# A change to a kernel

A Trainium2 kernel in raw Bass. Each change is traced through the code before it is run; then its result is given, and at the end why.

## The inputs

From the reference program:

~~~python
D_MODEL = 2048
BATCH = 1
SEQ = 512
DEPTH = 1
MIX_WIDTH = D_MODEL
MLSTM_WIDTH = MIX_WIDTH // 2
ATTN_WIDTH = MIX_WIDTH - MLSTM_WIDTH
MLSTM_HEADS = 4
MLSTM_HEAD_DIM = MLSTM_WIDTH // MLSTM_HEADS
MLSTM_CHUNK = 128
CONV_WIDTH = 5
ATTN_HEAD_DIM = 128
ATTN_HEADS = ATTN_WIDTH // ATTN_HEAD_DIM
ATTN_KV_HEADS = 2
ATTN_KV_WIDTH = ATTN_KV_HEADS * ATTN_HEAD_DIM
WINDOW = 128
ATTN_BLOCK = 128
ROPE_THETA = 10000.0
D_FF = -(-(8 * D_MODEL) // (3 * 256)) * 256
N_GATES = 4 * MLSTM_HEADS
IN_PROJ = 4 * MLSTM_WIDTH + N_GATES + ATTN_WIDTH + 2 * ATTN_KV_WIDTH
EPS = 1e-6
NEG_INF = -1e30
kernel_name = 'hymba_mlstm_swa_adaln_block'
_drawn_inputs = setup_inputs
def setup_inputs(seed: int = 0) -> dict:
    key = jax.random.key(seed)
    ks = jax.random.split(key, 20)
    f32 = jnp.float32
    s_d = D_MODEL ** -0.5
    x = jax.random.normal(ks[0], (BATCH, SEQ, D_MODEL), f32)
    c = jax.random.normal(ks[1], (BATCH, D_MODEL), f32)
    positions = (jnp.arange(SEQ, dtype=jnp.int32)[None, :]
                 + jax.random.randint(ks[2], (BATCH, 1), 0, 4096, dtype=jnp.int32))
    w_ada = jax.random.normal(ks[3], (DEPTH, D_MODEL, 6 * D_MODEL), f32) * s_d
    b_ada = 0.02 * jax.random.normal(ks[4], (DEPTH, 6 * D_MODEL), f32)
    g_norm1 = 1.0 + 0.02 * jax.random.normal(ks[5], (DEPTH, D_MODEL), f32)
    g_norm2 = 1.0 + 0.02 * jax.random.normal(ks[6], (DEPTH, D_MODEL), f32)
    w_in = jax.random.normal(ks[7], (DEPTH, D_MODEL, IN_PROJ), f32) * s_d
    f_bias = jnp.linspace(3.0, 6.0, MLSTM_HEADS, dtype=f32)
    zero_b = jnp.zeros((MLSTM_HEADS,), f32)
    base = jnp.concatenate([zero_b, f_bias, zero_b, f_bias])
    b_gates = base[None, :] + 0.1 * jax.random.normal(ks[8], (DEPTH, N_GATES), f32)
    w_conv = jax.random.normal(ks[9], (DEPTH, CONV_WIDTH, 2 * MLSTM_WIDTH), f32) * (CONV_WIDTH ** -0.5)
    b_conv = 0.02 * jax.random.normal(ks[10], (DEPTH, 2 * MLSTM_WIDTH), f32)
    g_mlstm_out = 1.0 + 0.02 * jax.random.normal(ks[11], (DEPTH, MLSTM_WIDTH), f32)
    sink = 0.5 * jax.random.normal(ks[12], (DEPTH, ATTN_HEADS), f32)
    g_attn_out = 1.0 + 0.02 * jax.random.normal(ks[13], (DEPTH, ATTN_WIDTH), f32)
    w_out = jax.random.normal(ks[14], (DEPTH, MIX_WIDTH, D_MODEL), f32) * (MIX_WIDTH ** -0.5)
    w_gate = jax.random.normal(ks[15], (DEPTH, D_MODEL, D_FF), f32) * s_d
    w_up = jax.random.normal(ks[16], (DEPTH, D_MODEL, D_FF), f32) * s_d
    w_down = jax.random.normal(ks[17], (DEPTH, D_FF, D_MODEL), f32) * (D_FF ** -0.5)
    g_final = 1.0 + 0.02 * jax.random.normal(ks[18], (D_MODEL,), f32)
    return {'x': x, 'c': c, 'positions': positions, 'w_ada': w_ada, 'b_ada': b_ada,
            'g_norm1': g_norm1, 'g_norm2': g_norm2, 'w_in': w_in, 'b_gates': b_gates,
            'w_conv': w_conv, 'b_conv': b_conv, 'g_mlstm_out': g_mlstm_out, 'sink': sink,
            'g_attn_out': g_attn_out, 'w_out': w_out, 'w_gate': w_gate, 'w_up': w_up,
            'w_down': w_down, 'g_final': g_final}
def setup_inputs(seed=0):
    import zlib
    import numpy as np
    out = dict(_drawn_inputs(seed))
    spreads = {}
    factors = {'g_norm1': 8.0,
     'g_norm2': 4.296,
     'b_conv': 8.0,
     'g_mlstm_out': 8.0,
     'sink': 8.0,
     'g_attn_out': 6.919,
     'g_final': 2.819}
    for name, (base, spread) in spreads.items():
        noise = np.random.default_rng([zlib.crc32(name.encode()), seed]).standard_normal(out[name].shape)
        drawn = base * np.exp(spread * noise) if base else spread * noise
        out[name] = __import__('jax').numpy.asarray(drawn.astype(out[name].dtype))
    for name, factor in factors.items():
        out[name] = (out[name] * factor).astype(out[name].dtype)
    return out
~~~

## The kernel

This version passes the check below. Parts that the changes do not touch are left out, as marked.

~~~python
from contextlib import ExitStack
import numpy as np
import concourse.bass as bass
from concourse import mybir
F32 = mybir.dt.float32
F32R = mybir.dt.float32r
I32 = mybir.dt.int32
ALU = mybir.AluOpType
ACT = mybir.ActivationFunctionType
AX = mybir.AxisListType
P = 128
D = 2048
S = 512
KT = D // P
# ... lines 15 to 25 left out
EPS = 1e-6
# ... lines 27 to 41 left out
class Chain:
    def __init__(self, eng, sem):
        self.eng, self.sem, self.base, self.n = eng, sem, 0, 0
    def link(self, ins):
        ins.then_inc(self.sem, 1)
        self.n += 1
        self.eng.wait_ge(self.sem, self.base + self.n)
# ... lines 49 to 54 left out
def program(nc, x, c, positions, w_ada, b_ada, g1, g2, w_in, b_gates, w_conv, b_conv, gm, sink, ga,
            w_out, w_gate, w_up, w_down, gf, rope_inv, out):
    ctx = ExitStack()
    with ctx:
# ... lines 59 to 78 left out
        ones = sb("ones", [P, P])
        cols = sb("cols", [P, C_END])
        modp = sb("modp", [P, 12, KT])
        mod = sb("mod", [P, 6, KT])
        csil = sb("csil", [P, KT])
# ... lines 84 to 94 left out
        ssq, rsx, halfneg, dd, rr, mv, ve, rs, st6 = (
# ... lines 96 to 102 left out
        araw = [sb(f"araw{i}", [P, D]) for i in range(2)]
        acc = sb("acc", [P, D])
        big = top[0]
        top[0] += 2 * KT * S * 4
        (h_hi, h_lo), _ = region(big, [("h_hi", [P, KT, S], F32R), ("h_lo", [P, KT, S], F32R)])
        (o_hi, o_lo), _ = region(big, [("o_hi", [P, KT, S], F32R), ("o_lo", [P, KT, S], F32R)])
        (f_hi, f_lo), _ = region(big, [("f_hi", [P, KT, S], F32R), ("f_lo", [P, KT, S], F32R)])
        (yout, gfb), _ = region(big, [("yout", [P, TB, D], F32), ("gfb", [P, D], F32)])
# ... lines 111 to 117 left out
        (xnT, xst0, xst1, hf), end0 = region(mix, [
            ("xnT", [P, KT, S], F32), ("xst0", [P, D], F32), ("xst1", [P, D], F32), ("hf", [P, 2, S], F32)])
        xst = [xst0, xst1]
        (stg, posi, ang, kf, ar2, junk), _ = region(big, [
            ("stg", [P, 3, P], F32), ("posi", [P, S], I32), ("ang", [P, S], F32), ("kf", [P, S], F32),
            ("ar2", [P, S], F32), ("junk", [P, D], F32)])
# ... lines 124 to 131 left out
        (xT, xs0, xs1, sqt, ssum), end3 = region(mix, [
            ("xT", [P, KT, S], F32), ("xs0", [P, TB, S], F32), ("xs1", [P, TB, S], F32),
            ("sqt", [P, 2, S], F32), ("ssum", [P, S], F32)])
        (ht, hu), _ = region(mix + size([P, KT, S]), [("ht", [P, 2, S], F32), ("hu", [P, 2, S], F32)])
        (sqd,), _ = region(mix + size([P, KT, S]), [("sqd", [P, 4, S], F32)])
# ... lines 137 to 141 left out
        ps = [ctx.enter_context(nc.psum_tensor(f"ps{i}", [P, S], F32)) for i in range(8)]
        def sem(name):
            return ctx.enter_context(nc.semaphore(name))
        const_ld, x_ld, masks_ok, cst_T, cst_ok = map(sem, ["const_ld", "x_ld", "masks_ok", "cst_T", "cst_ok"])
        x_ld = [x_ld, sem("x_ld1")]
        ssq_ok, ms_ok, rsx_ok, xn_ok, xT_ps, xT_sb = map(
            sem, ["ssq_ok", "ms_ok", "rsx_ok", "xn_ok", "xT_ps", "xT_sb"])
        silu_sig, silu_ok, trig_in, trig_ok = map(sem, ["silu_sig", "silu_ok", "trig_in", "trig_ok"])
        ada_ld = [sem(f"ada_ld{i}") for i in range(4)]
        ada_acc, ada_sum, modp_ok, mod_ok = map(sem, ["ada_acc", "ada_sum", "modp_ok", "mod_ok"])
        hhi_ok, hlo_ok = map(sem, ["hhi_ok", "hlo_ok"])
        w_ld = [sem("w_ld0"), sem("w_ld1")]
        whi_ok, wlo_ok, w_used = map(sem, ["whi_ok", "wlo_ok", "w_used"])
        gate_sb, gate_sel, gate_rows, gate_exp, gate_ln, arow_ok, gcol_ps, gcol_sb, em_ok = map(
            sem, ["gate_sb", "gate_sel", "gate_rows", "gate_exp", "gate_ln", "arow_ok", "gcol_ps",
                  "gcol_sb", "em_ok"])
        proj_sb, conv_pre, conv_sig, conv_ok, vtr_ps, v_ok = map(
            sem, ["proj_sb", "conv_pre", "conv_sig", "conv_ok", "vtr_ps", "v_ok"])
        sel_ok, bc_ps, bc_sb, md_ok, s_ps, e_ok, p_ok, num_ps, num_used = map(
            sem, ["sel_ok", "bc_ps", "bc_sb", "md_ok", "s_ps", "e_ok", "p_ok", "num_ps", "num_used"])
        var_ok, rs_ok, hn_ok, ht_ps, mT_ok = map(sem, ["var_ok", "rs_ok", "hn_ok", "ht_ps", "mT_ok"])
        rot_ok, rope_ok = map(sem, ["rot_ok", "rope_ok"])
        as_ps, nm_ok, ex_ok, es_ok, pt_ps, pt_sb, pv_ps, ao_ok = map(
            sem, ["as_ps", "nm_ok", "ex_ok", "es_ok", "pt_ps", "pt_sb", "pv_ps", "ao_ok"])
        assq_ok, ams_ok, ars_ok, aon_ok, at_ps, ohi_ok, olo_ok, mhi_ok, mlo_ok = map(
            sem, ["assq_ok", "ams_ok", "ars_ok", "aon_ok", "at_ps", "ohi_ok", "olo_ok", "mhi_ok", "mlo_ok"])
# ... lines 168 to 175 stand in the diff
        yt_ps, y_sb, gf_ld, y_ok, y_okb, y_out = map(sem, ["yt_ps", "y_sb", "gf_ld", "y_ok", "y_okb", "y_out"])
        dve_chain, pool_chain = map(sem, ["dve_chain", "pool_chain"])
        NB = 45
        NC_, ND = 16, 132
        HALF0 = [(0, 0), (0, 1), (1, 0), (1, 1)]
        ROPE = [convin[:, i, 2:2 + S] for i in range(4)] + [sigo[:, i, :] for i in range(2)] + \
               [qk[:, i, :] for i in range(4)]
        QH, KG = ROPE[2:], ROPE[:2]
        UNITS = [(n, h) for h in range(AH) for n in range(TB)]
        M_FROM = 6
        EARLY = 4
        SUM1, SUM2 = KT - 3, KT - 1
        SPLIT_AT = (8, 13)
        def C_BANK(u):
            return 4 * ((u + 1) % 2)
        def blocks(n):
            return [k for k in (n - 1, n, n + 1) if 0 <= k < TB]
# ... lines 193 to 198 left out
        def _(sp):
# ... lines 200 to 212 left out
            def ada_src(q, kt):
                return w_ada[0, kt * P:(kt + 1) * P, q * D:(q + 1) * D]
# ... lines 215 to 246 left out
            body(0, lambda g: slice(g * 1024, g * 1024 + 256), slice(2 * D, 3 * D), 0, start=1)
            with sp.Fori(1, HEADS) as h:
                body(h, lambda g: bass.ds(h * 256 + g * 1024, 256), bass.ds(h * D + 2 * D, D), 0)
            tail = [COL_AK, COL_AQ, COL_AV, COL_AQ + 256]
            body(4, lambda g: slice(tail[g], tail[g] + 256), slice(2 * D, 3 * D), 8)
            for j in range(5):
                if j < 4:
                    w_slot((1 + j) % 2, 41 + j, slice(COL_AQ + 512 + (j // 2) * 256, COL_AQ + 768 + (j // 2) * 256), j % 2)
                for i in range(2 if j else 0):
                    ada_slot(i, 40 + 2 * (j - 1) + i, slice(3 * D, 4 * D), 8 + 2 * (j - 1) + i)
# ... lines 257 to 263 left out
            for v in range(NC_):
                u, ks = v // 4, v % 4
                v_load(v % 2, v, w_out, slice(ks * 512, ks * 512 + 512), slice(u * 512, u * 512 + 512))
                ada_slot(v % 2, 48 + v, slice((4 + v // 8) * D, (5 + v // 8) * D), 8 + v % 8)
                if ks == (2 if u else 3):
                    if u < 2:
                        sp.wait_ge(at_ps, 8)
                    else:
                        sp.wait_ge(ct_ps, u - 1)
# ... lines 273 to 286 left out
            dn(NC_ + 8 + 12 * (NCH - 1), slice((NCH - 1) * CH, NCH * CH))
            sp.wait_ge(v_used, 4 * 144)
# ... lines 289 to 297 left out
        def _(pool):
# ... lines 299 to 307 left out
            pool.memset(ones[:], 1.0).then_inc(masks_ok, 1)
# ... lines 309 to 317 left out
            def body(h, mixing, steps=8, last=NB):
                for j in range(steps):
                    if not isinstance(h, int) or 3 + 8 * h + j < last:
                        lo(3 + 8 * h + j, (1 + j) % 2)
                    if mixing and j == 4:
                        pool.wait_ge(var_ok, h)
                        pool.tensor_tensor(rs, ve, halfneg, ALU.pow).then_inc(rs_ok, 1)
# ... lines 325 to 335 left out
            def vlo(v):
                pool.wait_ge(vhi_ok, v + 1)
                pool.tensor_tensor(wlo[v % 2][:], wraw[v % 2][:], whi[v % 2][:].bitcast(F32), ALU.subtract)\
                    .then_inc(wlo_ok, 1)
            for v in range(3):
                vlo(v)
            pool.wait_ge(ams_ok, 1)
            pool.tensor_tensor(rs, ve, halfneg, ALU.pow).then_inc(ars_ok, 1)
            vlo(3)
            def add_squares(sq0, ss0, count):
                for n in range(count):
                    pool.wait_ge(sq_ok, sq0 + n + 1)
                    if n == 0:
                        pool.tensor_copy(ssum[:], sqt[:, 0, :]).then_inc(ssum_ok, 1)
                    else:
                        pool.wait_ge(ssum_ok, ss0 + n)
                        pool.tensor_tensor(ssum[:], ssum[:], sqt[:, n % 2, :], ALU.add).then_inc(ssum_ok, 1)
            add_squares(0, 0, SUM1)
            pool.wait_ge(n_ms, 1)
            pool.tensor_tensor(rs, ve, halfneg, ALU.pow).then_inc(n_rs, 1)
            add_squares(KT, SUM1, SUM2)
            pool.wait_ge(n_ms, 2)
            pool.tensor_tensor(rs, ve, halfneg, ALU.pow).then_inc(n_rs, 1)
        @block.scalar
        def _(act):
            A = nc.scalar.activation
            act.wait_ge(cst_ok, 1)
            A(tiny[:, 40:56], cols[:, C_C:C_C + 16], ACT.Sigmoid).then_inc(silu_sig, 1)
            for tb in range(TB):
# ... lines 365 to 367 left out
                A(junk[:], xst[tb % 2][:], ACT.Square, accum_out=ssq[:, tb:tb + 1]).then_inc(ssq_ok, 1)
                for q in range(4):
                    act.wait_ge(xT_ps, 4 * tb + q + 1)
                    A(xnT[:, 4 * q:4 * q + 4, tb * P:(tb + 1) * P],
                      ps[q % 2][:].rearrange("p (k t) -> p k t", k=4), ACT.Copy).then_inc(xT_sb, 1)
            act.wait_ge(trig_in, 1)
            A(sinT[:], ang[:], ACT.Sin, scale=invf[:, 1:2]).then_inc(trig_ok, 1)
            A(ar2[:], ang[:], ACT.Abs).then_inc(trig_ok, 1)
            act.wait_ge(trig_ok, 2)
            A(cosT[:], ar2[:], ACT.Sin, scale=-1.0, bias=halfpi).then_inc(trig_ok, 1)
            def hi(s, par, cnt):
                act.wait_ge(w_ld[par], 16 * cnt)
                A(whi[par][:], wraw[par][:], ACT.Copy).then_inc(whi_ok, 1)
# ... lines 381 to 384 left out
            for kt in range(KT):
                A(h_hi[:, kt, :], xnT[:, kt, :], ACT.Identity, scale=mod[:, 1, kt:kt + 1],
                  bias=mod[:, 0, kt:kt + 1]).then_inc(hhi_ok, 1)
            act.wait_ge(w_used, 2)
            hi(2, 0, 2)
            def gates():
                act.wait_ge(gate_rows, 1)
                A(az[:], az[:], ACT.Sigmoid).then_inc(gate_exp, 1)
                act.wait_ge(gate_exp, 1)
                A(az[:], az[:], ACT.Ln).then_inc(gate_ln, 1)
            def exp_minus_m():
                act.wait_ge(gcol_sb, 1)
                A(acol[:, 10 * GR:14 * GR], acol[:, 10 * GR:14 * GR], ACT.Exp, scale=-1.0).then_inc(em_ok, 1)
            def evac(dst, bank, n):
                act.wait_ge(w_used, n)
                A(dst, ps[bank][:], ACT.Copy).then_inc(proj_sb, 1)
            def o_gate(h, kind):
# ... lines 402 to 405 left out
                for i in range(2):
                    act.wait_ge(w_used, tile_done(h, 3, i))
                    A(sigo[:, i, :], ps[2 + i][:], ACT.Sigmoid if kind == "head" else ACT.Copy).then_inc(proj_sb, 1)
            def exps(m, i, base):
# ... lines 410 to 412 left out
                for j in range(i + 1):
                    col = PAIR[(i, j)] * GR
                    A(Et[:, j, :], md[:, 0, :] if j == i else bc[:, 0, i * P:(i + 1) * P], ACT.Exp, scale=-1.0,
                      bias=acol[:, bass.ds(m + col, 1)])
                for j in range(i, TB):
                    col = PAIR[(3 - i, 3 - j)] * GR + 32
                    last = A(Et[:, j + 1, :], md[:, 1, :] if j == i else bc[:, 1, i * P:(i + 1) * P], ACT.Exp,
                             scale=-1.0, bias=acol[:, bass.ds(m + col, 1)])
                last.then_inc(e_ok, 1)
            def rot(k):
# ... lines 423 to 426 left out
                A(R[0:64, :], ROPE[k][64:P, :], ACT.Copy)
                A(R[64:P, :], ROPE[k][0:64, :], ACT.Copy).then_inc(rot_ok, 1)
            def body(h, kind, steps=8):
                mixing = kind in ("head", "tail")
                m = h - 1
                for j in range(steps):
# ... lines 433 to 438 left out
                    if j == 0 and mixing:
                        for d in range(2):
                            act.wait_ge(bc_ps, h)
                            A(bc[:, d, :], ps[6 + d][:], ACT.Copy).then_inc(bc_sb, 1)
# ... lines 443 to 456 left out
                    if kind in ("first", "head") and j in (5, 6):
                        for i in range(2):
                            t = 2 * (j - 5) + i
                            act.wait_ge(conv_pre, h * 4 + (t + 1))
                            A(Pt[:, i, 0:4, :].rearrange("p a b -> p (a b)"), qk[:, t, :], ACT.Sigmoid)\
# ... lines 462 to 472 left out
                    if j == 7:
                        act.wait_ge(vtr_ps, h + 1)
                        for i in range(2):
                            A(V[:, 2 * i:2 * i + 2, 0:HD], ps[4 + i][:].rearrange("p (c e) -> p c e", c=2),
                              ACT.Copy).then_inc(v_ok, 1)
# ... lines 478 to 488 left out
            def m_high(g):
                A(o_hi[:, 4 * g:4 * g + 4, :], mT[:, 4 * g:4 * g + 4, :], ACT.Copy).then_inc(mhi_ok, 1)
            def vhi(v, par, cnt, base=None):
                act.wait_ge(v_ld[par], cnt)
                A(whi[par][:], wraw[par][:], ACT.Copy).then_inc(vhi_ok, 1)
            def pt_copy(u):
# ... lines 495 to 499 left out
                A(prT[:, u % 2, 0:w], ps[2][:, 0:w], ACT.Copy).then_inc(pt_sb, 1)
            for u, (n, hh) in enumerate(UNITS):
# ... lines 502 to 505 left out
                A(pr[:, u % 2, 0:w], sc[:, u % 2, 0:w], ACT.Exp, scale=-1.0, bias=sm[:, u, 0:1],
                  accum_out=sm[:, u, 1:2]).then_inc(ex_ok, 1)
                A(sm[:, u, 2:3], sinkb[:, hh:hh + 1], ACT.Exp, bias=sm[:, u, 0:1]).then_inc(es_ok, 1)
# ... lines 509 to 516 left out
                elif u == M_FROM + 18:
                    act.wait_ge(v_used, 4)
                    vhi(2, 0, 32)
            pt_copy(31)
            for n in range(TB):
                act.wait_ge(ao_ok, 29 + n)
                if n:
                    act.wait_ge(assq_ok, n)
                A(ajunk[:], aout[:, n, :], ACT.Square, accum_out=ssq[:, n:n + 1]).then_inc(assq_ok, 1)
            act.wait_ge(v_used, 8)
            vhi(3, 1, 32)
            for k in range(8):
                act.wait_ge(at_ps, k + 1)
                A(o_hi[:, 8 + k, :], ps[k % 4][:], ACT.Copy, scale=cols[:, C_GA + k:C_GA + k + 1]).then_inc(ohi_ok, 1)
            def squares(ss0, summed, n, ready, count):
                act.wait_ge(ready, count)
                if n >= summed:
                    dst = sqd[:, n - summed, :]
                else:
                    if n >= 2:
                        act.wait_ge(ssum_ok, ss0 + n - 1)
# ... lines 538 to 550 stand in the diff
                act.wait_ge(v_ld[par], vb * 8 + 16 * (k // 2 + 2))
                A(whi[par][:], wraw[par][:], ACT.Copy).then_inc(vhi_ok, 1)
            for kt in range(KT):
                if kt in SPLIT_AT:
                    split_step(16, SPLIT_AT.index(kt))
                act.wait_ge(n_mul, kt + 1)
                A(f_hi[:, kt, :], ht[:, kt % 2, :], ACT.Identity, scale=mod[:, 4, kt:kt + 1],
                  bias=mod[:, 3, kt:kt + 1]).then_inc(fhi_ok, 1)
            def g_unit(v4, c4):
                for i in range(4):
                    act.wait_ge(v_used, v4 + (i + 1))
                    if isinstance(c4, int) and c4 == 0:
                        pass
                    else:
                        act.wait_ge(alo_ok, c4 + (i - 3))
                    A(gs[:, i, :], ps[i][:], ACT.Sigmoid).then_inc(sig_ok, 1)
            def u_unit(uu):
                for i in range(4):
                    act.wait_ge(f_free, uu * 4 + (i + 1))
                    A(a_hi[:, i, :], gs[:, i, :], ACT.Copy).then_inc(ahi_ok, 1)
# ... lines 571 to 583 left out
            for k in range(4):
                if k < 2:
                    split_step(144, k)
                for i in range(4):
                    squares(SUM1, SUM2, 4 * k + i, f_free, 4 * 62 + 4 * k + i + 1)
            act.wait_ge(n_rs, 2)
            act.wait_ge(y_sb, KT)
            for tb in range(2, TB):
                A(yout[:, tb, :], yout[:, tb, :], ACT.Copy, scale=rs[:, tb:tb + 1]).then_inc(y_okb, 1)
        @block.vector
        def _(dve):
# ... lines 595 to 602 left out
            def ada_op(n, slot, ld, cnt, kt, first):
# ... lines 604 to 606 left out
                else:
                    dve.wait_ge(ada_acc, n)
                    V_.scalar_tensor_tensor(out=acc[:], in0=slot[:], scalar=csil[:, kt:kt + 1], in1=acc[:],
                                            op0=ALU.mult, op1=ALU.add).then_inc(ada_acc, 1)
            def ada_take(n, which, bank):
                dve.wait_ge(ada_sum, n + 1)
                j = 4 * (n % 4) if isinstance(n, int) else None
                V_.tensor_reduce(modp[:, which, j:j + 4], ps[bank][:].rearrange("p (a b) -> p a b", a=4), AX.X, ALU.add)\
                    .then_inc(modp_ok, 1)
            def mean_square(tb):
                dve.wait_ge(ssq_ok, tb + 1)
                V_.tensor_scalar(rsx[:, tb:tb + 1], ssq[:, tb:tb + 1], 1.0 / D, EPS, ALU.mult, ALU.add)\
# ... lines 619 to 627 left out
            def trig_round(scale):
                ch.link(V_.tensor_scalar(kf[:], ang[:], 1.0 / (TWO_PI * scale), MAGIC, ALU.mult, ALU.add))
                ch.link(V_.tensor_scalar(kf[:], kf[:], -MAGIC, None, ALU.add))
                for part in (PI_1, PI_2, PI_3):
                    ch.link(V_.scalar_tensor_tensor(out=ang[:], in0=kf[:], scalar=-part * scale, in1=ang[:],
                                                    op0=ALU.mult, op1=ALU.add))
# ... lines 634 to 637 left out
            for hidx, (q, half) in enumerate(HALF0):
# ... lines 639 to 652 left out
                for b in range(4):
                    ada_take(4 * hidx + b, q + 6 * half, 4 + b)
            dve.wait_ge(modp_ok, 16)
            def add_bias(q):
                ch.link(V_.tensor_tensor(mod[:, q, :], modp[:, q, :], modp[:, q + 6, :], ALU.add))
                ch.link(V_.tensor_tensor(mod[:, q, :], mod[:, q, :], cols[:, C_BA + 16 * q:C_BA + 16 * q + 16], ALU.add))
            def scale_gain(q, g):
                return (V_.scalar_tensor_tensor(out=mod[:, q, :], in0=mod[:, q, :], scalar=1.0,
                                                in1=cols[:, g:g + 16], op0=ALU.add, op1=ALU.mult))
# ... lines 662 to 666 left out
            for kt in range(KT):
                if kt >= 2:
                    dve.wait_ge(hlo_ok, kt - 1)
                ch.link(V_.tensor_scalar(hf[:, kt % 2, :], xnT[:, kt, :], mod[:, 1, kt:kt + 1],
                                         mod[:, 0, kt:kt + 1], ALU.mult, ALU.add))
# ... lines 672 to 681 left out
            def gates_in():
                dve.wait_ge(w_used, 2)
                V_.tensor_scalar(gsb[:], ps[4][0:GATES, :], bgate[:, 0:1], None, ALU.add).then_inc(gate_sb, 1)
            def gate_rows_():
                dve.wait_ge(gate_sel, 1)
                for dst, bank in ((li, 5), (zz, 6)):
                    ch.link(V_.tensor_copy(dst[0:32, :], ps[bank][0:32, :]))
                    ch.link(V_.tensor_copy(dst[32:64, :], ps[bank][32:64, ::-1]))
# ... lines 690 to 695 left out
                ch.link(V_.tensor_tensor(zz[:], zz[:], az[:], ALU.add))
                def chunk(j):
                    return slice(j * P, (j + 1) * P)
                for j in range(TB):
                    ch.link(V_.tensor_tensor_scan(bb[:, chunk(j)], ones[0:64, :], zz[:, chunk(j)], 0.0,
                                                  ALU.mult, ALU.add))
                ch.link(V_.tensor_tensor(aa[:], li[:], bb[:], ALU.subtract))
                for j in range(TB):
# ... lines 704 to 706 left out
                    ch.link(V_.tensor_tensor(blm[:, j + 1:j + 2], bb[:, e:e + 1], mx[:, e:e + 1], ALU.add))
                ch.link(V_.tensor_copy(mnat[0:32, :], mx[0:32, :]))
                ch.link(V_.tensor_copy(mnat[32:64, :], mx[32:64, ::-1]))
                ch.link(V_.tensor_tensor(az[0:32, :], bb[0:32, :], mx[0:32, :], ALU.add))
                ch.link(V_.tensor_tensor(az[32:64, :], bb[32:64, ::-1], mx[32:64, ::-1], ALU.add))
                for j in range(TB):
                    for i in range(j, TB):
# ... lines 714 to 718 left out
                        elif i > j:
                            ch.link(V_.tensor_tensor(off, off, bl, ALU.add))
# ... lines 721 to 724 left out
                        else:
                            ch.link(V_.tensor_scalar(arow[0:32, k, :], aa[0:32, chunk(j)], off[0:32], None, ALU.add))
                            ch.link(V_.tensor_scalar(arow[32:64, k, :], back, off[32:64], None, ALU.add))
# ... lines 728 to 753 left out
            def combine(m, j):
# ... lines 755 to 764 left out
                V_.scalar_tensor_tensor(out=hm[:, j, :], in0=ps[7][:, 0:HD], scalar=rr[:, 1:2], in1=hm[:, j, :],
                                        op0=ALU.mult, op1=ALU.add).then_inc(num_used, 1)
# ... lines 767 to 770 left out
                if j == TB - 1:
                    V_.tensor_scalar(ve, mv.rearrange("p (c k) -> p c k", k=2)[:, :, 1], EPS, None, ALU.add)\
# ... lines 773 to 787 left out
            def conv(h, t):
                dve.wait_ge(proj_sb, h * 8 + (2 if t < 2 else 4))
                tile = h * 2 + (t if t < 2 else 6 + t)
                ch.link(V_.tensor_scalar(qk[:, t, :], convin[:, t, 0:S], cols[:, bass.ds(tile + C_WC, 1)],
                                         cols[:, bass.ds(tile + C_BC, 1)], ALU.mult, ALU.add))
                for k in range(1, CONV):
                    ins = V_.scalar_tensor_tensor(out=qk[:, t, :], in0=convin[:, t, k:k + S],
                                                  scalar=cols[:, bass.ds(tile + (C_WC + 16 * k), 1)],
                                                  in1=qk[:, t, :], op0=ALU.mult, op1=ALU.add)
                    if k < CONV - 1:
                        ch.link(ins)
                ins.then_inc(conv_pre, 1)
# ... lines 800 to 804 left out
            def rope(k):
# ... lines 806 to 811 left out
                V_.tensor_tensor(ROPE[k], ROPE[k], R, ALU.add).then_inc(rope_ok, 1)
            def ada_b(par, m_base, j, kt, first, cnt):
# ... lines 814 to 816 left out
                else:
                    dve.wait_ge(ada_acc, m_base + (32 + j))
                    V_.scalar_tensor_tensor(out=acc[:], in0=araw[par][:], scalar=csil[:, kt:kt + 1], in1=acc[:],
                                            op0=ALU.mult, op1=ALU.add).then_inc(ada_acc, 1)
            def body(h, kind, steps=8):
                mixing = kind in ("head", "tail")
                m = h - 1
                for j in range(steps):
# ... lines 825 to 860 left out
                    if kind != "end" and j in (6, 7):
                        which = h + 2 if kind != "tail" else 2 + 6
                        for b in range(2):
                            dve.wait_ge(ada_sum, h * 4 + (17 + 2 * (j - 6) + b))
                            q = 4 * (2 * (j - 6) + b)
                            V_.tensor_reduce(modp[:, bass.ds(which, 1), q:q + 4].rearrange("p a k -> p (a k)"),
                                             ps[6 + b][:].rearrange("p (a b) -> p a b", a=4), AX.X, ALU.add)\
                                .then_inc(modp_ok, 1)
                if kind == "end":
                    for b in range(4):
                        ada_take(36 + b, 3 + 6, 4 + b)
# ... lines 872 to 880 left out
            def vlo(v_hi, par):
                dve.wait_ge(vhi_ok, v_hi)
                V_.tensor_tensor(wlo[par][:], wraw[par][:], whi[par][:].bitcast(F32), ALU.subtract)\
                    .then_inc(vlo_ok, 1)
            def softmax_in(u):
# ... lines 886 to 892 left out
                V_.tensor_tensor_reduce(out=sc[:, u % 2, 0:w], in0=ps[u % 2][:, 0:w], in1=mask3[:, m0:m0 + w],
                                        scale=-AD ** -0.5, scalar=nsink[:, hh:hh + 1], op0=ALU.add, op1=ALU.min,
                                        accum_out=sm[:, u, 0:1]).then_inc(nm_ok, 1)
            def head_out(u):
                n, hh = UNITS[u]
                dve.wait_ge(es_ok, u + 1)
                ch.link(V_.tensor_tensor(sm[:, u, 3:4], sm[:, u, 1:2], sm[:, u, 2:3], ALU.add))
# ... lines 900 to 920 left out
            V_.tensor_scalar(ve, ssq, 1.0 / (AH * AD), EPS, ALU.mult, ALU.add).then_inc(ams_ok, 1)
# ... lines 922 to 924 left out
            for k in range(8):
                dve.wait_ge(ohi_ok, k + 1)
                V_.scalar_tensor_tensor(out=o_lo[:, 8 + k, :], in0=ps[k % 4][:], scalar=cols[:, C_GA + k:C_GA + k + 1],
                                        in1=o_hi[:, 8 + k, :].bitcast(F32), op0=ALU.mult, op1=ALU.subtract)\
                    .then_inc(olo_ok, 1)
            def add_x(u):
                dve.wait_ge(ct_ps, u + 1)
                for i in range(4):
                    V_.tensor_tensor(xT[:, 4 * u + i, :], xT[:, 4 * u + i, :], ps[C_BANK(u) + i][:], ALU.add)\
                        .then_inc(c_add, 1)
            for v in range(2, NC_):
                u = v // 4
                if v >= 4:
                    ada_b(v % 2, 48, v, 8 + v % 8, v % 8 == 0, 16 * (8 + 24 + v // 2 + 1))
                if v == 7:
                    for b in range(4):
# ... lines 941 to 980 stand in the diff
            last.then_inc(n_dg, 1)
            dve.wait_ge(n_bc, 1)
            def split_step(vb, k):
                dve.wait_ge(vhi_ok, vb + (k + 3))
# ... lines 985 to 990 stand in the diff
                    dve.wait_ge(fhi_ok, kt - 1)
                V_.tensor_tensor(ht[:, kt % 2, :], xT[:, kt, :], ps[7][:], ALU.mult).then_inc(n_mul, 1)
                dve.wait_ge(n_mul, kt + 1)
                ch.link(V_.tensor_scalar(hu[:, kt % 2, :], ht[:, kt % 2, :], mod[:, 4, kt:kt + 1],
                                         mod[:, 3, kt:kt + 1], ALU.mult, ALU.add))
                dve.wait_ge(fhi_ok, kt + 1)
                V_.tensor_tensor(f_lo[:, kt, :], hu[:, kt % 2, :], f_hi[:, kt, :].bitcast(F32), ALU.subtract)\
                    .then_inc(flo_ok, 1)
            def g_unit(c4):
                for i in range(4):
                    dve.wait_ge(sig_ok, c4 + (i + 1))
                    V_.tensor_tensor(gs[:, i, :], ps[i][:], gs[:, i, :], ALU.mult).then_inc(f_free, 1)
            def u_unit(v4, uu, c4):
                dve.wait_ge(f_free, uu * 4)
                for i in range(4):
                    dve.wait_ge(v_used, v4 + (i + 1))
# ... lines 1007 to 1010 left out
            def d_tile(v4, u, bank, i):
                t = 4 * u + i
                dve.wait_ge(v_used, v4 + (i + 1))
                V_.scalar_tensor_tensor(out=xT[:, t, :], in0=ps[bank + i][:], scalar=mod[:, 5, t:t + 1],
                                        in1=xT[:, t, :], op0=ALU.mult, op1=ALU.add).then_inc(f_free, 1)
# ... lines 1016 to 1032 left out
                    split_step(i * 12 + 24, k)
            dve.wait_ge(f_free, 4 * 62)
            def y_tile(u, i):
                t = 4 * u + i
                dve.wait_ge(yt_ps, 4 * u + i + 1)
                V_.tensor_tensor(yout[:, :, t * P:(t + 1) * P],
                                 ps[4 * (u % 2) + i][:].rearrange("p (b f) -> p b f", b=TB),
                                 gfb[:, t * P:(t + 1) * P].unsqueeze(1).to_broadcast([P, TB, P]), ALU.mult)\
                    .then_inc(y_sb, 1)
            for u in range(4):
                for i in range(4):
                    d_tile(4 * (144 + u), u, 4 * (u % 2), i)
                    if i == 1 and u:
                        if u == 1:
                            dve.wait_ge(gf_ld, 16)
                        for k in range(4):
                            y_tile(u - 1, k)
# ... lines 1050 to 1056 stand in the diff
            dve.wait_ge(n_rs, 2)
            dve.wait_ge(y_sb, KT)
            for tb in range(2):
                V_.tensor_scalar(yout[:, tb, :], yout[:, tb, :], rs[:, tb:tb + 1], None, ALU.mult).then_inc(y_ok, 1)
        @block.tensor
        def _(pe):
            def mm3(o, w_hi, w_lo, m_hi, m_lo, first, last):
                pe.matmul(o, w_hi, m_hi, start=first, stop=False)
                pe.matmul(o, w_hi, m_lo, start=False, stop=False)
                return pe.matmul(o, w_lo, m_hi, start=False, stop=last)
            pe.wait_ge(const_ld, 16 * 13)
            pe.wait_ge(masks_ok, 5)
            for i, (n, off) in enumerate(((96, 0), (96, C_BA), (80, C_WC))):
                last = pe.transpose(ps[7][:, off:off + n], stg[0:n, i, :], ident[0:n, 0:n])
            last.then_inc(cst_T, 1)
            def x_block(tb):
                pe.wait_ge(xn_ok, tb + 1)
# ... lines 1074 to 1080 left out
            def ada_turn(hidx, banks, j0=0):
                if j0 == 0:
                    pe.wait_ge(ada_acc, hidx * 8 + 8)
                for b, bank in enumerate(banks):
                    for i in range(4):
                        j = 4 * (j0 + b) + i
                        last = pe.transpose(ps[bank][:, i * P:(i + 1) * P], acc[:, j * P:(j + 1) * P], ident[:])
                    last.then_inc(ada_sum, 1)
            pe.wait_ge(cst_ok, 1)
            x_block(0)
            ada_turn(0, (4, 5, 6, 7))
# ... lines 1092 to 1094 left out
            ada_turn(1, (4, 5, 6, 7))
            x_block(3)
            pe.wait_ge(modp_ok, 8)
            ada_turn(2, (4, 5, 6, 7))
            pe.wait_ge(modp_ok, 12)
            ada_turn(3, (4, 5, 6, 7))
            def gate(kt):
                pe.wait_ge(hlo_ok, kt + 1)
                last = mm3(ps[4][:], w3(whi[0], 16)[:, kt, :], w3(wlo[0], 16)[:, kt, :], h_hi[:, kt, :], h_lo[:, kt, :],
                           kt == 0, kt == KT - 1)
                if kt in (7, 15):
                    last.then_inc(w_used, 1)
            def first_group(kt, done=False):
                for i in range(2):
                    last = mm3(ps[i][:], w3(whi[1], 8)[:, kt, i * P:(i + 1) * P], w3(wlo[1], 8)[:, kt, i * P:(i + 1) * P],
                               h_hi[:, kt, :], h_lo[:, kt, :], kt == 0, False)
                    if done:
# ... lines 1112 to 1120 left out
            for kt in range(8, KT):
                gate(kt)
            first_group(7, done=True)
            def slot(h, j):
                par, g, kk = (1 + j) % 2, j // 2, j % 2
                pe.wait_ge(wlo_ok, h * 8 + (2 + j))
                for i in range(2):
                    bank = 2 * (g % 2) + i
                    if kk == 0 and not (isinstance(h, int) and 8 * h + 2 * g + i < 4):
                        pe.wait_ge(proj_sb, h * 8 + (2 * g + i - 3))
                    for k in range(8):
                        last = mm3(ps[bank][:], w3(whi[par], 8)[:, k, i * P:(i + 1) * P],
# ... lines 1133 to 1189 left out
            def body(h, kind, steps=8):
                mixing = kind in ("head", "tail")
                m = h - 1
                for j in range(steps):
# ... lines 1194 to 1211 left out
                    if j == 6:
                        ada_turn(h + 4, (6, 7))
                    if j == 7:
                        pe.wait_ge(modp_ok, h * 4 + 18)
                        ada_turn(h + 4, (6, 7), 2)
                        turn_v(h, mixing)
                if kind == "end":
                    pe.wait_ge(modp_ok, 36)
                    pe.wait_ge(v_ok, 10)
                    ada_turn(9, (4, 5, 6, 7))
# ... lines 1222 to 1257 left out
            def m_piece(n):
# ... lines 1259 to 1264 left out
                last = mm3(ps[C_BANK(0) + i][:], w3(whi[v], 4)[:, k, i * P:(i + 1) * P],
                           w3(wlo[v], 4)[:, k, i * P:(i + 1) * P], o_hi[:, 4 * v + k, :], o_lo[:, 4 * v + k, :],
                           v == 0 and k == 0, False)
                if k == 3:
                    last.then_inc(v_used, 1)
# ... lines 1270 to 1273 left out
                att_turn(u)
                if u + 2 < 32:
                    att_scores(u + 2)
                if u >= M_FROM:
                    m_piece(piece)
                    piece += 1
                if u >= 1:
                    att_values(u - 1)
            att_values(31)
            while piece < 32:
                m_piece(piece)
                piece += 1
            pe.wait_ge(ao_ok, 32)
            pe.wait_ge(aon_ok, TB)
            for k in range(8):
                if k >= 4:
                    pe.wait_ge(olo_ok, k - 3)
# ... lines 1291 to 1302 stand in the diff
                if isinstance(v, int) and v < EARLY:
                    pe.wait_ge(wlo_ok, NB + v + 1)
                else:
                    pe.wait_ge(vlo_ok, v + (1 - EARLY))
                for i in range(4):
                    if bank_free is not None:
                        pe.wait_ge(*bank_free(i))
                    for k in range(4):
                        if tile_ready is not None and i == 0:
                            pe.wait_ge(*tile_ready(k))
                        last = mm3(ps[o + i][:], w3(whi[par], 4)[:, k, i * P:(i + 1) * P],
                                   w3(wlo[par], 4)[:, k, i * P:(i + 1) * P], m_hi[:, k0 + k, :], m_lo[:, k0 + k, :],
                                   first and k == 0, last_ and k == 3)
                    last.then_inc(v_used, 1)
            for v in range(2, NC_):
                u, ks = v // 4, v % 4
                free = ready = None
                if u == 0:
                    ready = lambda k, v=v: (olo_ok, 4 * (v - 2) + k + 1)
                elif ks == 0 and u == 1:
                    free = lambda i: (olo_ok, 4 + i + 1)
                elif ks == 0:
                    free = lambda i, u=u: (c_add, 4 * (u - 2) + i + 1)
                    if u == 2:
                        pe.wait_ge(modp_ok, 44)
                vslot(v % 2, v, C_BANK(u), o_hi, o_lo, 4 * ks, ks == 0, ks == 3, free, ready)
                if ks == 1 and u:
                    turn_x(u - 1)
# ... lines 1331 to 1351 stand in the diff
                    pe.wait_ge(flo_ok, 4 * ks + k + 1)
                    for i in range(4):
                        last = mm3(ps[i][:], w3(whi[ks % 2], 4)[:, k, i * P:(i + 1) * P],
                                   w3(wlo[ks % 2], 4)[:, k, i * P:(i + 1) * P], f_hi[:, 4 * ks + k, :],
                                   f_lo[:, 4 * ks + k, :], ks == 0 and k == 0, ks == 3 and k == 3)
                        if k == 3:
                            last.then_inc(v_used, 1)
            for ks in range(4):
                vslot(ks % 2, 20 + ks, 4, f_hi, f_lo, 4 * ks, ks == 0, ks == 3)
            def unit_free(uu):
                return lambda i: (f_free, uu * 4 + (i - 7))
            with pe.Fori(0, NCH - 1) as i:
                for k in range(4):
                    vslot(k % 2, i * 12 + (24 + k), 0, f_hi, f_lo, 4 * k, k == 0, k == 3,
                          unit_free(i * 6 + 2) if k == 0 else None)
                pe.wait_ge(alo_ok, i * 4 + 4)
                for k in range(4, 8):
# ... lines 1369 to 1372 left out
            def turn_y(u):
                for i in range(4):
                    pe.wait_ge(f_free, 4 * 62 + 4 * u + i + 1)
                    for tb in range(TB):
                        last = pe.transpose(ps[4 * (u % 2) + i][:, tb * P:(tb + 1) * P],
                                            xT[:, 4 * u + i, tb * P:(tb + 1) * P], ident[:])
                    last.then_inc(yt_ps, 1)
            pe.wait_ge(alo_ok, 4 * NCH)
            for u in range(4):
                par = u % 2
                pe.wait_ge(vlo_ok, 145 + u - EARLY)
                for i in range(4):
                    if u < 2:
                        pe.wait_ge(f_free, 4 * (60 + u) + i + 1)
                    else:
                        pe.wait_ge(y_sb, 4 * (u - 2) + i + 1)
                    for k in range(4):
                        last = mm3(ps[4 * (u % 2) + i][:], w3(whi[par], 4)[:, k, i * P:(i + 1) * P],
                                   w3(wlo[par], 4)[:, k, i * P:(i + 1) * P], a_hi[:, k, :], a_lo[:, k, :], k == 0, k == 3)
                    last.then_inc(v_used, 1)
                    if i == 1 and u:
# ... lines 1394 to 1400 stand in the diff
    half = AD // 2
    inv = (10000.0 ** (-np.arange(half) * 2.0 / AD)).astype(np.float32)
    t = np.empty((P, 2), np.float32)
    t[:half, 0] = inv
    t[half:, 0] = inv
    t[:half, 1] = -1.0
    t[half:, 1] = 1.0
    return t
def kernel(**inputs):
    import concourse.bacc as _bacc
    from concourse.bass_utils import run_bass_kernel_spmd as _run
    nc = _bacc.Bacc("TRN2", target_bir_lowering=False, num_devices=1)
    arrays, args = {}, []
    for name in _INS:
        a = np.ascontiguousarray(inputs[name])
        arrays[f"in_{name}"] = a
        args.append(nc.dram_tensor(f"in_{name}", a.shape, mybir.dt.from_np(a.dtype), kind="ExternalInput").ap())
# ... lines 1418 to 1420 left out
    args.append(nc.dram_tensor("out", (1, S, D), F32, kind="ExternalOutput").ap())
# ... lines 1422 to 1424 left out
~~~

## The check

Each version is built for the chip and then run in the instruction-level simulator with its race detector on. The run must end, and the outputs must be finite and agree with the reference within bounds. A version can fail by a data race, a semaphore race, a deadlock, NaN or inf, wrong values, a read of memory that it has not written, or a refusal by the build. The simulator fills memory that was never written with NaN and refuses most reads of bytes that still belong to an earlier tile.

## Change 1, to the kernel above

~~~diff
--- before.py
+++ after.py
@@ -168,8 +168,8 @@
         v_ld = [sem("v_ld0"), sem("v_ld1")]
         xs_ld = [sem("xs_ld0"), sem("xs_ld1")]
         vhi_ok, vlo_ok, v_used = map(sem, ["vhi_ok", "vlo_ok", "v_used"])
-        c_sb, ct_ps, c_add, sq_ok, ssum_ok, sum_ok = map(
-            sem, ["c_sb", "ct_ps", "c_add", "sq_ok", "ssum_ok", "sum_ok"])
+        c_sb, xl_sb, ct_ps, c_add, sq_ok, ssum_ok, sum_ok = map(
+            sem, ["c_sb", "xl_sb", "ct_ps", "c_add", "sq_ok", "ssum_ok", "sum_ok"])
         n_ps, n_ms, n_rs, n_dg, n_bc, n_mul, fhi_ok, flo_ok = map(
             sem, ["n_ps", "n_ms", "n_rs", "n_dg", "n_bc", "n_mul", "fhi_ok", "flo_ok"])
         f_free, sig_ok, ahi_ok, alo_ok = map(sem, ["f_free", "sig_ok", "ahi_ok", "alo_ok"])
@@ -538,13 +538,19 @@
                     dst = sqt[:, n % 2, :]
                 A(dst, xT[:, n, :], ACT.Square).then_inc(sq_ok, 1)
             for v in range(2, NC_):
+                if v == NC_ - 1:
+                    act.wait_ge(ct_ps, 4)
+                    for i in range(4):
+                        A(xT[:, 12 + i, :], ps[C_BANK(2) + i][:], ACT.Copy).then_inc(xl_sb, 1)
+                    for i in range(3):
+                        squares(0, SUM1, 12 + i, c_add, 13 + i)
                 act.wait_ge(v_used, 4 * v + 4)
+                if v == NC_ - 1:
+                    squares(0, SUM1, 15, c_add, 16)
                 vhi(v + 2, v % 2, 16 * (v // 2 + 2))
                 if v % 4 == 2 and v >= 4:
                     for i in range(4):
                         squares(0, SUM1, 4 * (v // 4 - 1) + i, c_add, 4 * (v // 4 - 1) + i + 1)
-            for i in range(4):
-                squares(0, SUM1, 12 + i, c_add, 13 + i)
             def split_step(vb, k):
                 act.wait_ge(v_used, vb * 4 + (4 * k + 4))
                 par = k % 2
@@ -941,40 +947,44 @@
                         ada_take(40 + b, 4 + 6, 4 + b)
                 if v % 4 == 2 and v >= 4:
                     add_x(u - 1)
-                if v % 4 == 3:
+                if v % 4 == 3 and u < 3:
                     for i in range(4):
                         dve.wait_ge(v_used, 4 * v + i + 1)
                         V_.tensor_scalar(xT[:, 4 * u + i, :], ps[C_BANK(u) + i][:], mod[:, 2, 4 * u + i:4 * u + i + 1],
                                          None, ALU.mult).then_inc(c_sb, 1)
                 if v < NC_ - 1:
                     vlo(v + 3, v % 2)
-            for b in range(4):
+            def join_squares(n, sq, done=False):
+                if n == 0:
+                    dve.wait_ge(ssum_ok, sq)
+                else:
+                    dve.wait_ge(sq_ok, sq)
+                ins = V_.tensor_tensor(sqd[:, 0, :], sqd[:, 0, :], sqd[:, n, :] if n else ssum[:], ALU.add)
+                if done:
+                    ins.then_inc(sum_ok, 1)
+                else:
+                    ch.link(ins)
+            for i in range(4):
+                dve.wait_ge(xl_sb, i + 1)
+                dve.wait_ge(v_used, 4 * NC_ - 3 + i)
+                V_.scalar_tensor_tensor(out=xT[:, 12 + i, :], in0=ps[C_BANK(3) + i][:], scalar=mod[:, 2, 12 + i:13 + i],
+                                        in1=xT[:, 12 + i, :], op0=ALU.mult, op1=ALU.add).then_inc(c_add, 1)
+                if i == 2:
+                    dve.wait_ge(sq_ok, SUM1 + 1)
+                    join_squares(0, SUM1)
+                    join_squares(1, 15)
+            join_squares(2, KT, done=True)
+            for b in range(3):
                 ada_take(44 + b, 5 + 6, 4 + b)
-            dve.wait_ge(c_sb, 16)
-            add_x(3)
-            def join_squares(sq, ss, direct):
-                for n in range(1, direct + 1):
-                    if n < direct:
-                        dve.wait_ge(sq_ok, sq - direct + n + 1)
-                        part = sqd[:, n, :]
-                    else:
-                        dve.wait_ge(sq_ok, sq)
-                        dve.wait_ge(ssum_ok, ss)
-                        part = ssum[:]
-                    ins = V_.tensor_tensor(sqd[:, 0, :], sqd[:, 0, :], part, ALU.add)
-                    if n < direct:
-                        ch.link(ins)
-                ins.then_inc(sum_ok, 1)
-            join_squares(KT, SUM1, KT - SUM1)
-            vlo(NC_ + 2, 1)
+            def mean_squares(k):
+                dve.wait_ge(n_ps, k)
+                V_.tensor_scalar(ve, ps[0][:, 0:4], 1.0 / D, EPS, ALU.mult, ALU.add).then_inc(n_ms, 1)
+            mean_squares(1)
+            ada_take(47, 5 + 6, 7)
             dve.wait_ge(modp_ok, 48)
             for q in (3, 4, 5):
                 add_bias(q)
             ch.link(scale_gain(4, C_G2))
-            def mean_squares(k):
-                dve.wait_ge(n_ps, k)
-                V_.tensor_scalar(ve, ps[6 * (2 - k)][:, 0:4], 1.0 / D, EPS, ALU.mult, ALU.add).then_inc(n_ms, 1)
-            mean_squares(1)
             dve.wait_ge(n_rs, 1)
             for tb in range(TB):
                 last = V_.tensor_scalar(sqt[:, 0, tb * P:(tb + 1) * P], ident[:], rs[:, tb:tb + 1], None, ALU.mult)
@@ -985,6 +995,8 @@
                 V_.tensor_tensor(wlo[k % 2][:], wraw[k % 2][:], whi[k % 2][:].bitcast(F32), ALU.subtract)\
                     .then_inc(vlo_ok, 1)
             for kt in range(KT):
+                if kt == 2:
+                    vlo(NC_ + 2, 1)
                 if kt in SPLIT_AT:
                     split_step(16, SPLIT_AT.index(kt))
                 if kt >= 2:
@@ -1050,7 +1062,8 @@
                 if u < 2:
                     split_step(144, u)
             y_tile(3, 0)
-            join_squares(2 * KT, SUM1 + SUM2, KT - SUM2)
+            dve.wait_ge(sq_ok, 2 * KT)
+            join_squares(0, SUM1 + SUM2, done=True)
             for k in range(1, 4):
                 y_tile(3, k)
             mean_squares(2)
@@ -1291,12 +1304,14 @@
                 for n in range(TB):
                     last = pe.transpose(ps[k % 4][:, n * P:(n + 1) * P], aout[:, n, k * P:(k + 1) * P], ident[:])
                 last.then_inc(at_ps, 1)
-            def turn_x(u):
+            def turn_x(u, bank=None):
                 pe.wait_ge(xs_ld[u % 2], 16 * (u // 2 + 1))
-                pe.wait_ge(c_sb, 4 * (u + 1))
+                if bank is None:
+                    bank = C_BANK(u)
+                    pe.wait_ge(c_sb, 4 * (u + 1))
                 for i in range(4):
                     for tb in range(TB):
-                        last = pe.transpose(ps[C_BANK(u) + i][:, tb * P:(tb + 1) * P],
+                        last = pe.transpose(ps[bank + i][:, tb * P:(tb + 1) * P],
                                             xs[u % 2][:, tb, i * P:(i + 1) * P], ident[:])
                 last.then_inc(ct_ps, 1)
             def vslot(par, v, o, m_hi, m_lo, k0, first, last_, bank_free=None, tile_ready=None):
@@ -1331,21 +1346,23 @@
                 if v == 7:
                     pe.wait_ge(c_add, 4)
                     ada_turn(10, (4, 5, 6, 7))
-            pe.wait_ge(c_add, 12)
-            ada_turn(11, (4, 5, 6, 7))
-            turn_x(3)
-            def sum_columns(k, bank):
+                if v == 14:
+                    pe.wait_ge(c_add, 12)
+                    turn_x(3, C_BANK(2))
+            def sum_columns(k):
                 pe.wait_ge(sum_ok, k)
                 for tb in range(TB):
-                    last = pe.matmul(ps[bank][:, tb:tb + 1], sqd[:, 0, tb * P:(tb + 1) * P], ones[:, 0:1], start=True, stop=True)
+                    last = pe.matmul(ps[0][:, tb:tb + 1], sqd[:, 0, tb * P:(tb + 1) * P], ones[:, 0:1], start=True, stop=True)
                 last.then_inc(n_ps, 1)
+            pe.wait_ge(xl_sb, 4)
+            ada_turn(11, (4, 5, 6, 7))
+            pe.wait_ge(c_add, 16)
+            sum_columns(1)
             pe.wait_ge(modp_ok, 48)
-            sum_columns(1, 6)
             pe.wait_ge(n_dg, 1)
             for tb in range(TB):
                 last = pe.matmul(ps[7][:, tb * P:(tb + 1) * P], ones[:], sqt[:, 0, tb * P:(tb + 1) * P], start=True, stop=True)
             last.then_inc(n_bc, 1)
-            pe.wait_ge(c_add, 16)
             for ks in range(4):
                 pe.wait_ge(vlo_ok, 17 + ks - EARLY)
                 for k in range(4):
@@ -1394,7 +1411,7 @@
                         turn_y(u - 1)
             turn_y(3)
             pe.wait_ge(y_sb, 9)
-            sum_columns(2, 0)
+            sum_columns(2)
 _INS = ["x", "c", "positions", "w_ada", "b_ada", "g_norm1", "g_norm2", "w_in", "b_gates", "w_conv", "b_conv",
         "g_mlstm_out", "sink", "g_attn_out", "w_out", "w_gate", "w_up", "w_down", "g_final"]
 def rope_constants():
~~~

### Trace

1. The hunks in order.
- Semaphores: `xl_sb` is new.
- ACT, v loop: at v=15, after `ct_ps` 4, four copies go from `ps[C_BANK(2)+i]` to `xT[:,12+i]`. Squares 12 to 14 come before the `v_used` wait, and square 15 before `vhi`. The four squares after the loop go.
- DVE, v loop: the evacuation stops at u<3. A new loop folds x and the gated product into xT 12..15 (`c_add` 13..16). `join_squares` is rewritten, `ada_take(47)` follows `mean_squares(1)`, the `c_sb` 16 wait and `add_x(3)` go, and `ve` is read from `ps[0]`.
- DVE, norm loop: `vlo(NC_+2,1)` moves to kt==2.
- DVE, end: the second join takes the new form.
- PE: `turn_x` gains a bank argument. `turn_x(3)` moves to v=14, banks 4..7. `sum_columns` always uses bank 0. Waits on `xl_sb` and `c_add` are reordered.

2. Banks at v=14 and 15. `C_BANK` gives 4,0,4,0 for u=0..3. `turn_x(2)` at v=13 writes banks 4..7 and makes `ct_ps` 3. DVE at v=14 runs `add_x(2)` and makes `c_add` 12. PE waits `c_add` 12 before `turn_x(3, C_BANK(2))`, so the DVE reads of 4..7 are finished. `vslot` 15 writes banks 0..3 only, while ACT reads 4..7. Next PE writer of 4..7 is `ada_turn(11)`, behind `pe.wait_ge(xl_sb, 4)`. No engine pair meets in a bank here.

3. Are the x rows in place for the early `turn_x(3)`? It waits `xs_ld[1]` at 16*(3//2+1)=32. SP issues that load in its v=14 trip after `ct_ps` 2, which `turn_x(1)` gives at v=9. SP handles tile 15 only after that trip, so the load adds no cycle. The `c_sb` wait that this call skips guarded a bank holding evacuated products; here `c_add` 12 guards bank 4..7 instead.

4. Is xT 12..15 free when ACT writes it? It is written after `ct_ps` 4, which follows PE's v=14 work and, through `c_add` 12, DVE's. Some of the earlier tenants of those bytes lie in unprinted lines. The attention tail ends before v=2, whose tiles wait `olo_ok`, and xT 0..11 is in use by then. The write moves ahead by only one slot, whose operands are o and w tiles. No printed reader of `mix` falls between.

5. DVE fold, i=0: waits `xl_sb` 1 and `v_used` 4*16-3=61, which `vslot(15)` posts on the last matmul of bank 0. i=3 waits 64. The op has `in0=ps[0+i]`, `in1=xT`, scalar `mod[:,2,12+i]`: one PSUM tensor and one SBUF tensor, legal on VectorE. The value is product*gate + x, as before. The ACT write is ordered by `xl_sb`, which only ACT raises.

6. Possible cycle between ACT and DVE at the tail. ACT: square 12 waits `c_add` 13 and `ssum_ok` 0+12-1=11, goes to `sqt[:,0]`, `sq_ok` 13. Square 13 waits `c_add` 14, goes to `sqd[:,0]`, `sq_ok` 14. Square 14 waits 15, goes to `sqd[:,1]`, `sq_ok` 15. DVE after i=2 has issued `c_add` 15, then waits `sq_ok` 14, `ssum_ok` 13 and `sq_ok` 15; Pool reaches `ssum_ok` 13 from `sq_ok` 13. DVE i=3 then gives 16, ACT passes `v_used` 64, square 15 goes to `sqd[:,2]`, `sq_ok` 16. Each wait looks back, so the chain moves.

7. `join_squares` values: sqd0 += ssum (tiles 0..12), += sqd1 (14), += sqd2 (15). All sixteen tiles are included once, with sqd0 holding 13. The first two go through `ch.link`, covering read-after-write. The last raises `sum_ok` to 1. The old form also had two links and one final op, so the chain count stays the same for later loops.

8. Overlay of `sqd` and `xs0`: both begin at `mix + size([P, KT, S])`, and both take four S tiles. PE's last read of xs0 is `turn_x(2)`, and ACT has waited `ct_ps` 4 before square 13. xs1 sits after it. `ht`/`hu` take the same bytes later; DVE writes them only after `n_bc`, after PE's `sum_columns` read (`n_ps`) and after `sum_ok`. DVE writes the diagonal into `sqt[:,0]` after `ssum_ok` 13, Pool's last read of it. All three reuses close.

9. Bank 0 for the column sums. PE waits `c_add` 16, so DVE's reads of banks 0..3 are complete, then `sum_ok` 1. Each matmul has start=True on its own column; clearing bits leaves the other columns' data, and nothing accumulates. DVE reads `ps[0][:,0:4]` after `n_ps` 1. The next PE write to bank 0 is the up-front f group, after `n_dg`, which DVE raises after `n_ms` and `n_rs`. Closed by `pe.wait_ge(n_dg, 1)`.

10. Bank 7: `ada_turn(11)` fills it, `ada_take(47)` reads it, then PE writes the broadcast there. Between stands `pe.wait_ge(modp_ok, 48)`. Could DVE be stuck before that? `ada_take(44..46)` need `ada_sum` 45..47, then `mean_squares(1)` needs `n_ps`, which PE gives before its `modp_ok` 48 wait. In the old order PE waited 48 before summing; that wait now comes after `sum_columns(1)`, so it matches. `ada_turn(11)` waits `ada_acc` 96, from DVE's v=15 `ada_b`, before the fold.

11. `vlo(NC_+2, 1)` at kt==2. `vlo_ok` after v=2..14 is 13. PE wants 17+ks-4: 13 at ks=0, 14 at ks=1. The ks=0 slot needs `flo_ok` 1..4, which DVE provides without PE's help. The 14th comes at kt=2, before any split step. At kt=8 `split_step(16,0)` waits `vhi_ok` 19; ACT's half needs `v_used` 68, slot ks=0, satisfiable with `flo_ok` 4. At kt=13 `v_used` 72 needs `vlo_ok` 14 and `flo_ok` 8, both past. The wlo[1] overwrite is safe: `vhi_ok` 18 follows ACT's `v_used` 64. SP's refill of wraw[1] may now start later; its wait is unprinted, and its first consumer is the kt=13 split.

12. `ada_b` and `vlo` for v=14,15: `vslot(15)` needs `vlo_ok` 12, given at v=13; the DVE v=14 `vlo(17)` needs `vhi_ok` 17, from ACT after `v_used` 60. PE's new `c_add` 12 wait depends on `add_x(2)`, ahead of that vlo in the DVE queue. No loop.

13. Second norm: squares with summed=15 put n=15 in `sqd[:,0]`. The new code waits `sq_ok` 32 and `ssum_ok` 13+15=28, the old values. `sum_columns(2)` and `mean_squares(2)` used bank 0 before too, behind `y_sb` 9. `c_sb` now ends at 12, and the largest printed wait is 4*(2+1)=12.

14. Weighing. The riskiest access is ACT's read of banks 4..7 beside PE's reuse for `ada_turn(11)`, closed by `pe.wait_ge(xl_sb, 4)`. Next is the early xT write, some of whose former tenants are unprinted, but they end well before. Every new wait has a reachable count and the sums are complete. The forecast is that the version passes.

Verdict before the run: it passes the check (chance of passing: 88 in 100).

### Result

The version passed the check.

## Why change 1 passed

A near version failed with a data race:

~~~text
RaceCondition: Single-core race (core 0)
READ(sqd_128) without proper synchronization with prior op WRITE(sqd_128) which is Activation instruction #411, but this READ is only synchronized with Activation instructions through #410.
Prior Instruction I-1735 : ACT Activation wait:S[c_add]>=14 out=[dt.float32@sqd_128_set:[[2048, 128], [1, 512]]] in=[dt.float32@xT_121_set+6656:[[8192, 128], [1, 512]], 0, 1, 0] func=ActivationFunctionType.Square  update:S[sq_ok]++1
[cut]
~~~

From that version to this one:

~~~diff
--- before.py
+++ after.py
@@ -971,4 +971,5 @@
                                         in1=xT[:, 12 + i, :], op0=ALU.mult, op1=ALU.add).then_inc(c_add, 1)
                 if i == 2:
+                    dve.wait_ge(sq_ok, SUM1 + 1)
                     join_squares(0, SUM1)
                     join_squares(1, 15)
~~~

The easiest place to break is the first join, issued at `i == 2`. `join_squares(0, SUM1)` waits only `ssum_ok` 13, yet it reads `sqd[:, 0, :]` as well as `ssum`. With SUM1 = 13, tile 12 is the last square that goes through `sqt` and Pool. Tile 13 goes straight to `sqd[:, 0, :]` and posts `sq_ok` 14. Pool's thirteenth `ssum_ok` follows its wait for `sq_ok` 13, so it says nothing of that write. `join_squares(1, 15)` waits `sq_ok` 15, but after the first read.

The added `dve.wait_ge(sq_ok, SUM1 + 1)` is a wait for 14 and orders that write. The near version differs only by this line. Its message names the Activation Square that waits `S[c_add]>=14`, reads `xT_121_set+6656` (13 × 512, tile 13) and writes `sqd_128`. It says that the read is synchronized only through #410, one short of #411. That matches `sq_ok` 13 reached through Pool.

Before the change, the `n = 1` trip waited `sq_ok` 15 (16 - 3 + 1 + 1) ahead of any read of `sqd[:, 0, :]`, which covers square 13 too. The rule is that, of the work of engines other than the incrementing one, a semaphore covers only what the incrementing engine had waited for. It comes from the code and the message.

On a chip. No chip run of this version is shown, and a pass in the simulator leaves that open.

The trace in hindsight. The forecast was right. Step 6 decided it: it lists "waits `sq_ok` 14, `ssum_ok` 13 and `sq_ok` 15" and places square 13 in `sqd[:,0]`. It used the waits to exclude a cycle, though, and neither it nor step 7 says that `ssum_ok` 13 leaves square 13 uncovered. Step 14 ranked the bank 4..7 copies as the riskiest access. Steps 3, 4 and 11 leaned on left-out lines: the load of `xs`, the earlier tenants of xT 12..15, and the refill of `wraw[1]`. The pass settles these doubts for the simulator only.

To carry over. When a reduction is split so that some partial results bypass the helper engine, check for each joined operand that a wait before its first read covers its own writer; of the other engines' writes, the helper's count covers only those that the helper waited for.
